# A change to a kernel

A Trainium2 kernel in raw Bass. Each change is traced through the code before it is run; then its result is given, and at the end why.

## The inputs

From the reference program:

~~~python
D_MODEL = 1024
BATCH = 1
SEQ = 256
DEPTH = 2
GRID_W = 64
CTX_LEN = 256
N_MIXERS = 2
N_POOL_LAYERS = (DEPTH + 1) // 2
N_DELTA_LAYERS = DEPTH // 2
NORM_EPS = 1e-6
POOL_WINDOWS = (2, 4, 8, 16)
N_POOL_GROUPS = 4
POOL_GROUP = D_MODEL // N_POOL_GROUPS
DN_HEADS = 8
DN_HEAD_DIM = D_MODEL // DN_HEADS
DN_CONV = 5
DN_CHUNK = 64
PEER_HEADS = 8
PEER_KEY_DIM = 256
PEER_N_KEYS = 128
PEER_N_EXPERTS = PEER_N_KEYS ** 2
PEER_TOPK = 16
PEER_BLOCK = 128
kernel_name = "hybrid_pool_deltanet_peer_dit"
_drawn_inputs = setup_inputs
def setup_inputs(seed: int = 0) -> dict:
    key = jax.random.key(seed)
    ks = jax.random.split(key, 24)
    D = D_MODEL
    f32 = jnp.float32
    nrm = lambda k, shape, s: jax.random.normal(k, shape, f32) * s
    dt = jnp.exp(jax.random.uniform(ks[13], (N_DELTA_LAYERS, 2, DN_HEADS), f32,
                                    minval=float(np.log(1e-3)), maxval=float(np.log(1e-1))))
    return {
        "x": nrm(ks[0], (BATCH, SEQ, D), 1.0),
        "c": nrm(ks[1], (BATCH, D), 1.0),
        "ctx": nrm(ks[2], (BATCH, CTX_LEN, D), 1.0),
        "c_ctx": nrm(ks[3], (D,), 1.0),
        "mod_w": nrm(ks[4], (DEPTH, D, 6 * D), 0.5 * D ** -0.5),
        "mod_b": nrm(ks[5], (DEPTH, 6 * D), 0.02),
        "norm1_g": 1.0 + nrm(ks[6], (DEPTH, D), 0.02),
        "norm2_g": 1.0 + nrm(ks[7], (DEPTH, D), 0.02),
        "pool_w": nrm(ks[8], (N_POOL_LAYERS, N_POOL_GROUPS, POOL_GROUP, POOL_GROUP), POOL_GROUP ** -0.5),
        "pool_scale": 1.0 + nrm(ks[9], (N_POOL_LAYERS, D), 0.1),
        "dn_w_in": nrm(ks[10], (N_DELTA_LAYERS, D, 4 * D + 4 * DN_HEADS), D ** -0.5),
        "dn_conv_w": nrm(ks[11], (N_DELTA_LAYERS, DN_CONV, 3 * D), DN_CONV ** -0.5),
        "dn_a_log": jnp.log(jax.random.uniform(ks[12], (N_DELTA_LAYERS, 2, DN_HEADS), f32, minval=1.0, maxval=16.0)),
        "dn_dt_bias": dt + jnp.log(-jnp.expm1(-dt)),
        "dn_norm_g": 1.0 + nrm(ks[14], (N_DELTA_LAYERS, DN_HEAD_DIM), 0.02),
        "dn_w_out": nrm(ks[15], (N_DELTA_LAYERS, D, D), D ** -0.5),
        "peer_wq": nrm(ks[16], (DEPTH, D, PEER_HEADS * PEER_KEY_DIM), D ** -0.5),
        "peer_keys": nrm(ks[17], (DEPTH, PEER_HEADS, 2, PEER_N_KEYS, PEER_KEY_DIM // 2), (PEER_KEY_DIM // 2) ** -0.5),
        "peer_u": nrm(ks[18], (DEPTH, PEER_N_EXPERTS, D), D ** -0.5),
        "peer_v": nrm(ks[19], (DEPTH, PEER_N_EXPERTS, D), 0.5),
        "final_g": 1.0 + nrm(ks[20], (D,), 0.02),
    }
def setup_inputs(seed=0):
    import zlib
    import numpy as np
    out = dict(_drawn_inputs(seed))
    spreads = {}
    factors = {'ctx': 3.055,
     'c_ctx': 4.378,
     'norm1_g': 4.146,
     'norm2_g': 3.287,
     'dn_norm_g': 8.0,
     'final_g': 2.952}
    for name, (base, spread) in spreads.items():
        noise = np.random.default_rng([zlib.crc32(name.encode()), seed]).standard_normal(out[name].shape)
        drawn = base * np.exp(spread * noise) if base else spread * noise
        out[name] = __import__('jax').numpy.asarray(drawn.astype(out[name].dtype))
    for name, factor in factors.items():
        out[name] = (out[name] * factor).astype(out[name].dtype)
    return out
~~~

## The kernel

This version passes the check below. Parts that the changes do not touch are left out, as marked.

~~~python
from contextlib import ExitStack
import numpy as np
import concourse.bass as bass
import concourse.mybir as mybir
F32 = mybir.dt.float32
F32R = mybir.dt.float32r
BF16 = mybir.dt.bfloat16
U32 = mybir.dt.uint32
I32 = mybir.dt.int32
ACT = mybir.ActivationFunctionType
ALU = mybir.AluOpType
AX = mybir.AxisListType
P = 128
D = 1024
NC = D // P
T = 256
# ... lines 17 to 21 left out
HEADS = 8
TOPK = 16
NKEYS = 128
NT = T // P
NQ = 2 * HEADS
# ... lines 27 to 29 left out
GRP = 512
N_GRP = 6 * D // GRP
FRONT_GRP = 10
MOD_TILES = (26, 30)
MOD_TRIP = 3
MOD_TILE0 = 5 * NC
NIN = 4 * NC
RING = 4
AHEAD = 2
L0 = NQ
W_IN = L0
# ... lines 41 to 44 left out
RECTS = [(lo, hi, TOPK // (lo + 1)) for lo, hi in RECTS]
PAIRS = [n for lo, hi, n in RECTS for a in range(lo, hi)]
PAIRS[8:] = [1] * 8
OFF = [sum(PAIRS[:a]) for a in range(TOPK)]
NCAND = sum(PAIRS)
TAIL = 8
NPICK = NT * HEADS * TOPK
# ... lines 52 to 57 stand in the diff
        def sb(name, shape, dt=F32):
            return ctx.enter_context(nc.sbuf_tensor(name, shape, dt))
# ... lines 60 to 64 left out
        raw_all = sb("raw", [P, RING, NC, P])
        raw = [raw_all[:, i] for i in range(RING)]
# ... lines 67 to 70 left out
        ident = sb("ident", [P, P])
# ... lines 72 to 81 left out
        g4_all = sb("g4", [P, 8 * NKEYS])
        g4 = [g4_all[:, 4 * NKEYS * i:4 * NKEYS * (i + 1)] for i in range(2)]
        flat = buf[:, :, :].rearrange("p b t -> p (b t)")
        def region(block, shape, dt=F32):
            n = int(np.prod(shape))
            if dt == BF16:
                n //= 2
            v = flat[:, block * T:block * T + n]
            if dt != F32:
                v = v.bitcast(dt)
            names = "abc"[:len(shape)]
            if len(shape) > 1:
                v = v.rearrange(f"p ({' '.join(names)}) -> p {' '.join(names)}",
                                **{c: s for c, s in zip(names[1:], shape[1:])})
            return v
# ... lines 97 to 103 left out
        res = [region(0, (NC, T)), region(116, (NC, T))]
# ... lines 105 to 180 left out
            return cc, slice(CH * cc, CH * cc + CH)
        keys = region(96, (NQ, NKEYS))
# ... lines 183 to 189 stand in the diff
        nrm_c = h_ctx = region(8, (NC, T))
        h_x = norm_out[3]
        inv_c, std_c = region(30, (T,)), region(31, (T,))
        rows_uv = [region(32 + 8 * i, (2, D)) for i in range(ROW_RING)]
        pick_hot = at(112 * T, TOPK, NCAND)
        mod_junk = region(112, (D,))
        late_tiles = [region(b, (D,)) for b in (64, 68, 72, 76, 116, 120)]
        late_sums = region(110, (MOD_TILES[1],))
# ... lines 198 to 201 left out
        pY = ctx.enter_context(nc.psum_tensor("pY", [P, 4, 512], F32))
        pS_pair = ctx.enter_context(nc.psum_tensor("pS", [P, 2, 512], F32))
        pG_pair = ctx.enter_context(nc.psum_tensor("pG", [P, 2, 512], F32))
        pS = [pS_pair[:, i] for i in range(2)]
# ... lines 206 to 215 left out
        raw_in = [sem(f"raw_in{i}") for i in range(RING)]
        hi_ready = sem("hi_ready")
        lo_ready = sem("lo_ready")
        block_done = sem("block_done")
        evacuated = sem("evacuated")
# ... lines 221 to 241 left out
        mod_ready = sem("mod_ready")
# ... lines 243 to 245 left out
        mod_tile_in = sem("mod_tile_in")
        mod_tile_used = sem("mod_tile_used")
# ... lines 248 to 259 left out
        scores_done = sem("scores_done")
        scores_read = sem("scores_read")
# ... lines 262 to 264 left out
        fin_ready = sem("fin_ready")
        y_tok = sem("y_tok")
        y_chan = sem("y_chan")
# ... lines 268 to 273 left out
        row_used = sem("row_used")
        h_tokens = sem("h_tokens")
        gated_flat = gated1[:, :, :].rearrange("p a b -> p (a b)")
# ... lines 277 to 282 stand in the diff
                return raw[j][:, :, :].rearrange("p c e -> p (c e)").rearrange("p (c e) -> p c e", c=2)
            return region(44 + 4 * j, (2, GRP))
# ... lines 285 to 346 left out
        KD = 2 * L0
        NKV = 2 * HEADS
        K2 = KD + NKV + NIN + NC
        E2 = 2 * NQ
        E3 = E2 + NKV + NIN + NC
# ... lines 352 to 369 left out
        def _(sp):
            sp.dma_start(c_vec, a["cT"]).then_inc(cvec_in, 16)
            def adaln_weights(n0, n1):
                for c in range(MOD_RING * n0, MOD_RING * n1):
                    if n0:
                        sp.wait_ge(mod_lo, c - MOD_RING + 1)
                    sp.dma_start(mod_slot(c % MOD_RING), a["mod_wT"][c]).then_inc(mod_in[c % MOD_RING], 16)
            sp.dma_start(ident[:, :], a["ident"]).then_inc(ident_in, 16)
            adaln_weights(0, 1)
            for dst, src in ((small[:, 0:DEPTH * NMOD], a["mod_bT"]),
                             (small[:, 96:96 + 2 * DEPTH * NC], a["gainT"]),
                             (pool_scale, a["pool_scaleT"])):
                sp.dma_start(dst, src).then_inc(consts_in, 16)
            sp.dma_start(res[1], a["ctxT"]).then_inc(tokens_in[0], 16)
            adaln_weights(1, 2)
            sp.dma_start(pool_w, a["pool_wT"]).then_inc(pool_w_in, 16)
            sp.dma_start(window[:, 8:16, :], a["window"][:, 8:16, :]).then_inc(window_in[0], 16)
            adaln_weights(2, 3)
            sp.dma_start(res[0], a["xT"]).then_inc(tokens_in[1], 16)
            adaln_weights(3, 4)
            sp.dma_start(window[:, 0:8, :], a["window"][:, 0:8, :]).then_inc(window_in[1], 16)
            adaln_weights(4, FRONT_GRP * RING // MOD_RING)
            def stream(k0, d0, n_blocks):
                with sp.Fori(0, n_blocks // RING) as n:
                    for j in range(RING):
# ... lines 395 to 405 stand in the diff
                    if k >= len(late_tiles):
                        sp.wait_ge(mod_tile_used, MOD_TILES[0] + k - len(late_tiles) + 1)
                    sp.dma_start(late_tiles[k % len(late_tiles)], a["mod_tiles"][MOD_TILES[0] + k]).then_inc(mod_in[k % len(late_tiles)], 16)
            def stream_conv():
                sp.wait_ge(row_used, 2 * NPICK)
                late_mods(0)
                for trip in range(1, (NKV + 3 * HEADS) // RING):
                    b = RING * trip
                    for j in range(RING):
# ... lines 415 to 426 stand in the diff
            stream(K2, L1, NQ)
            for f in range(2):
                sp.wait_ge(normed, 9 + f)
                sp.dma_start(out[:, 4 * f:4 * f + 4, :], nrm[:, 4 * f:4 * f + 4, :]).then_inc(out_done, 16)
            sp.wait_ge(out_done, 32)
        @block.scalar
        def _(act):
# ... lines 434 to 441 left out
            def norm(k, x, wait):
                wait()
                s.activation(norm_sq[k] if k < 4 else sq_c if k == 4 else sq, x, ACT.Square).then_inc(squares, 1)
                if k not in (3, 4, 5):
                    norm_root(k)
            def norm_root(k):
                act.wait_ge(mean_sq, k + 1)
                if k == 2 or k > 3:
                    act.wait_ge(normed, (1, None, k, k, k, 8)[k - 2])
                s.activation(norm_std[k] if k < 4 else std_c if k == 4 else std, norm_bank(k), ACT.Sqrt,
                             bias=eps[:, :]).then_inc(std_ready, 1)
            def split_hi(n, k0, j):
                k = RING * n + (k0 + j) if n is not None else k0 + j
                slot = (k0 + j) % RING
                rounds = (k0 + j) // RING + 1
                act.wait_ge(raw_in[slot], (n + rounds) * 16 if n is not None else 16 * rounds)
                act.wait_ge(block_done, k + 1)
                s.copy(hi[slot][:, :, :], raw[slot][:, :, :]).then_inc(hi_ready, 1)
            def h_high(src, q):
# ... lines 461 to 478 stand in the diff
                def gate_ident(i):
# ... lines 480 to 495 stand in the diff
                    act.wait_ge(dotted, n + 1)
                    s.activation(acts[:, i:i + 1], dots[:, i:i + 1], ACT.Gelu).then_inc(gate_steps, 1)
                    if i + 1 < NPICK:
                        gate_ident(i + 1)
                    act.wait_ge(gate_steps, 2 * n + 2)
                    if n >= DIAG_RING:
# ... lines 502 to 519 stand in the diff
                    if after and i == 74:
                        act.wait_ge(h_tokens, NT * (g + 1))
                        act.wait_ge(normed, 4 + g)
                        h_high(after, 0)
                        h_high(after, 1)
# ... lines 525 to 532 stand in the diff
            def mod_parts(*groups):
                for c in (RING * m + j for m in groups for j in range(RING)):
# ... lines 535 to 537 left out
                    s.copy(hi[c % RING][:, :, :].rearrange("p c e -> p (c e)"), mod_slot(c % MOD_RING).rearrange("p c e -> p (c e)")).then_inc(mod_hi, 1)
            def mod_rows(*groups):
                for m in groups:
                    act.wait_ge(mod_done, m * RING + RING + MOD_RING)
                    s.copy(row[m % 2], pS[m % 2][0:4, :]).then_inc(row_ready, 1)
            def to_sbuf(k, *groups):
                for w in groups:
                    act.wait_ge(z_mm, 4 * k + w + 1)
                    s.copy(z_tok[1 - k][:, w].rearrange("p r c -> p (r c)"), pY[:, w, :]).then_inc(z_sb, 1)
            act.wait_ge(silu_done, 1)
            cs = small[:, 128:128 + 2 * NC].rearrange("p (c b) -> p c b", b=2)
            s.copy(c_parts[:, :, 0:2], cs).then_inc(c_hi, 1)
# ... lines 550 to 552 left out
            s.activation(norm_sq[0], res[1], ACT.Square).then_inc(squares, 1)
# ... lines 554 to 590 left out
            def conv_blocks(k0, e0, w0, dst, nb, after=(None, None)):
                def centre(n, i):
                    for j in range(RING):
                        b = k0 + RING * i + j
                        split_hi(n, k0 + RING * i, j + AHEAD)
                        act.wait_ge(block_done, RING * n + (b + 1 + RING))
                        s.activation(dst[:, bass.ds(RING * n + (RING * i + j), 1), :], pY[:, j, 0:T].unsqueeze(1), ACT.Copy,
                                     scale=cw[:, 2, bass.ds(RING * n + (w0 + RING * i + j), 1)]).then_inc(tap_first, 1)
                def gate(n, i):
                    act.wait_ge(evacuated, RING * n + (2 + e0 + RING * i + RING))
                    x = dst[:, bass.ds(RING * n + RING * i, RING), :]
                    s.activation(x, x, ACT.Silu).then_inc(silu_c, 1)
                for i in range(2):
# ... lines 604 to 606 left out
                    if after[i]:
                        after[i]()
                with act.Fori(0, nb // RING - 2) as n:
# ... lines 610 to 612 left out
            KZ, EZ = KD + NKV + 3 * HEADS, E2 + NKV + 3 * HEADS
            def early_z(j):
                act.wait_ge(block_done, KZ + j + 1 + RING)
# ... lines 616 to 622 stand in the diff
                h_high(nrm, q)
            s.activation(k_sq[0], conv_c[:, 0:HEADS], ACT.Square).then_inc(l2_sq, 1)
# ... lines 625 to 710 left out
            for f in range(2):
                act.wait_ge(o_norm, f + 1)
                s.copy(h_hi[:, 4 * f:4 * f + 4, :], o_ch[:, 4 * f:4 * f + 4, :]).then_inc(h_hi_ready, 1)
            def square(c0, c1):
                s.activation(sq[:, c0:c1, :], res[0][:, c0:c1, :], ACT.Square).then_inc(squares, 1)
# ... lines 716 to 722 left out
            norm_root(6)
            for f in range(2):
                act.wait_ge(normed, 6 + f + 1)
                for c in range(4 * f, 4 * f + 4):
                    i = s.activation(h_hi[:, c, :], nrm[:, c, :], ACT.Identity, bias=mods[:, 1, 3 * NC + c, 0:1])
# ... lines 728 to 734 stand in the diff
        def _(ve):
            v = nc.vector
# ... lines 737 to 740 left out
            v.memset(mark[:, 13:14], 0.0).then_inc(lo_ready, RING)
            def mods_add(L, c0, c1, cols):
                v.tensor_tensor(mods[:, L, c0:c1], cols.rearrange("p (a b) -> p a b", b=2),
                                small[:, L * NMOD + c0:L * NMOD + c1].unsqueeze(2).to_broadcast([P, c1 - c0, 2]),
                                ALU.add).then_inc(mod_ready, 1)
            def mods_scale(L, sub):
                scale = mods[:, L, (3 * sub + 1) * NC:(3 * sub + 2) * NC]
                g = small[:, 96 + (2 * L + sub) * NC:96 + (2 * L + sub + 1) * NC]
                link(v.scalar_tensor_tensor(scale, scale, 1.0, g.unsqueeze(2).to_broadcast([P, NC, 2]), ALU.add, ALU.mult))
            def front_mods(k, s0, s1):
                ve.wait_ge(mods_T, 8 * s1)
                mods_add(0, s0 * NC, s1 * NC, pG[0][:, 16 * s0:16 * s1])
                ve.wait_ge(mod_ready, k + 1)
# ... lines 754 to 777 left out
            def norm_ctx(part):
# ... lines 779 to 783 left out
                else:
                    for c in (2 * part - 4, 2 * part - 3):
                        ins = v.tensor_scalar(nrm_c[:, c, :], hn_c[:, c, :], mods[:, 1, NC + c, 1:2], mods[:, 1, c, 1:2], ALU.mult, ALU.add)
                    if part == 5:
                        ins.then_inc(normed, 1)
            def norm(k, x, layer, sub, which):
                ve.wait_ge(std_ready, k + 1)
                link(v.reciprocal(inv_std, std))
                link(v.tensor_tensor(hn, x, inv_std.unsqueeze(1).to_broadcast([P, NC, T]), ALU.mult))
                for c in range(NC):
# ... lines 794 to 806 stand in the diff
                for c in range(c0, c1):
                    ve.wait_ge(pool_mm, 4 * (1 - which) + c // 2 + 1)
                    i = v.scalar_tensor_tensor(res[which][:, c, :], y_chunk(c), mods[:, 0, 2 * NC + c, which:which + 1],
                                               res[which][:, c, :], ALU.mult, ALU.add)
# ... lines 811 to 820 left out
            v.tensor_tensor(both_parts, ident[0:4, 0:2], ident[0:4, 2:4], ALU.add).then_inc(c_lo, 1)
# ... lines 822 to 845 left out
            def split_lo(n, k0, j):
                k = RING * n + (k0 + j) if n is not None else k0 + j
                slot = (k0 + j) % RING
                ve.wait_ge(hi_ready, k + 1)
                v.tensor_tensor(lo[slot][:, :, :], raw[slot][:, :, :], hi[slot][:, :, :].bitcast(F32), ALU.subtract).then_inc(lo_ready, 1)
# ... lines 851 to 889 left out
                    v.tensor_copy(top[0][:, n], best)
                    link(v.tensor_copy(top_idx[:, n], idx))
# ... lines 892 to 901 stand in the diff
                        link(v.tensor_copy(first, val[:, u, 0:1]))
                        v.tensor_tensor(val[:, u], val[:, u], first.to_broadcast([P, TOPK]), ALU.subtract).then_inc(exp_in, 1)
                    elif i == 1:
                        for lo_, hi_, nb in RECTS:
                            o = cand[:, OFF[lo_]:OFF[lo_] + (hi_ - lo_) * nb].rearrange("p (a b) -> p a b", b=nb)
                            ins = v.scalar_tensor_tensor(o, top[2][:, u, lo_:hi_].unsqueeze(2).to_broadcast([P, hi_ - lo_, nb]), float(NKEYS),
                                                         top[3][:, u, 0:nb].unsqueeze(1).to_broadcast([P, hi_ - lo_, nb]), ALU.mult, ALU.add)
                        ch.mark(ins)
                    elif i == 2:
                        link(v.tensor_tensor(pick_hot, pos[:, u].unsqueeze(2).to_broadcast([P, TOPK, NCAND]),
                                             iota[:, :].unsqueeze(1).to_broadcast([P, TOPK, NCAND]), ALU.is_equal))
                    elif i == 3:
                        link(v.tensor_tensor(pick_hot, pick_hot, cand.unsqueeze(1).to_broadcast([P, TOPK, NCAND]), ALU.mult))
                    elif i == 4:
                        link(v.tensor_reduce(pick, pick_hot, AX.X, ALU.add))
                        v.tensor_copy(expert[:, TOPK * u:TOPK * u + TOPK], pick).then_inc(picked, 1)
                    else:
                        ve.wait_ge(exp_done, u0 + u + 1)
# ... lines 920 to 926 stand in the diff
                def dot(i):
                    n = n0 + i
                    x = rows_uv[n % ROW_RING][:, 0]
                    if i % (NPICK // NT) == 0:
                        ve.wait_ge(h_tokens, NT * g + NT * i // NPICK + 1)
                    ve.wait_ge(row_in[n % ROW_RING], 16 * (n // ROW_RING + 1))
                    v.scalar_tensor_tensor(x, h_tok[NT * i // NPICK], 1.0, x, ALU.mult, ALU.mult, accum_out=dots[:, i:i + 1]).then_inc(dotted, 1)
                def mod_dot(n, which, units):
                    if which == 0:
                        ve.wait_ge(mod_tile_in, 16 * (n + 1))
                    acc = mod_sums[:, 2 * n + which:2 * n + which + 1]
                    if which:
                        v.scalar_tensor_tensor(mod_tile, mod_tile, 1.0, c_rows[:, which], ALU.mult, ALU.mult, accum_out=acc).then_inc(mod_tile_used, 1)
# ... lines 940 to 966 stand in the diff
                        h_low(g + 1, after)
                    if g == 0 and r in (9, 10, 14, 15) and i // TOPK > 2:
# ... lines 969 to 983 stand in the diff
                    ve.wait_ge(h_hi_ready, 2 * k + q + 1)
                    v.tensor_tensor(h_lo[:, c, :], src[:, c, :], h_hi[:, c, :].bitcast(F32), ALU.subtract).then_inc(h_split, 4)
            h_low(0, nrm)
            v.memset(mark[:, 7:8], 0.0).then_inc(normed, 1)
            for j in range(AHEAD):
                split_lo(None, 0, j)
# ... lines 990 to 997 stand in the diff
                    ch.loop(n, 2 * RING * 3)
                    for j in range(2 * RING):
                        ve.wait_ge(tap_first, 2 * RING * n + (c0 + j + 1))
                        for i in (0, 1, 3, 4):
                            t0, t1 = max(0, 2 - i), min(T, T + 2 - i)
                            o = dst[:, bass.ds(2 * RING * n + j, 1), t0:t1].rearrange("p o t -> p (o t)")
                            ins = v.scalar_tensor_tensor(o, pY[:, j % RING, t0 + i - 2:t1 + i - 2], cw[:, i, bass.ds(2 * RING * n + (w0 + j), 1)],
# ... lines 1005 to 1007 left out
                        ins.then_inc(evacuated, 1)
                        if j % RING < MOD_TRIP:
                            k = MOD_TRIP * (j // RING) + j % RING
                            ve.wait_ge(mod_in[k], 16 * n + 16 * (front_rounds + c0 // (2 * RING) + 1))
                            v.scalar_tensor_tensor(late_tiles[k], late_tiles[k], 1.0, c_late, ALU.mult, ALU.mult,
                                                   accum_out=late_sums[:, bass.ds(2 * MOD_TRIP * n + (MOD_TRIP * c0 // RING + k), 1)]).then_inc(mod_tile_used, 1)
# ... lines 1014 to 1075 left out
            def scan_update(b, st, q):
# ... lines 1077 to 1081 left out
                for d in range(2):
                    cc, _ = half(st, d)
# ... lines 1084 to 1254 left out
            ve.wait_ge(lo_ready, KD + NKV + NIN + AHEAD + RING)
# ... lines 1256 to 1258 left out
            for j in range(NC):
                split_lo(None, KD + NKV + NIN, j + AHEAD)
                ve.wait_ge(block_done, KD + NKV + NIN + j + 1 + RING)
                x = res[0][:, j, :]
                v.scalar_tensor_tensor(x, pS[j % 2][:, 0:T], gate1[:, j:j + 1], x, ALU.mult, ALU.add).then_inc(evacuated, 1)
                ve.wait_ge(evacuated, E3 - NC + 2 + j + 1)
# ... lines 1265 to 1273 left out
            for f in range(2):
                ve.wait_ge(h_hi_ready, 2 * 5 + f + 1)
                for c in range(4 * f, 4 * f + 4):
                    v.scalar_tensor_tensor(h_lo[:, c, :], nrm[:, c, :], mods[:, 1, 3 * NC + c, 0:1], h_hi[:, c, :].bitcast(F32),
# ... lines 1278 to 1288 stand in the diff
            for f in range(2):
                c = slice(4 * f, 4 * f + 4)
                v.tensor_tensor(nrm[:, c, :], hn[:, c, :], inv_std.unsqueeze(1).to_broadcast([P, 4, T]), ALU.mult).then_inc(normed, 1)
        @block.gpsimd
        def _(pool):
# ... lines 1294 to 1301 left out
            def keys_of(layer, split):
                pool.wait_ge(h_split, NC * split)
                pool.dma_start(keys, a["keysT"][layer]).then_inc(keys_in, 16)
            def gather_rows(g, table):
                for i in range(NPICK):
                    n = NPICK * g + i
                    if i % TOPK == 0:
                        pool.wait_ge(picked, NT * HEADS * g + i // TOPK + 1)
                    if n >= ROW_RING:
                        pool.wait_ge(row_used, n - ROW_RING + 1)
                    g_.indirect_dma_start(rows_uv[n % ROW_RING].rearrange("p a d -> p (a d)"), None, table,
                                          bass.IndirectOffsetOnAxis(expert[:, i:i + 1].bitcast(U32), 0)).then_inc(row_in[n % ROW_RING], 16)
# ... lines 1314 to 1355 left out
        def _(pe):
            t_ = nc.tensor
# ... lines 1358 to 1382 left out
            def norm(k):
                pe.wait_ge(squares, k + 1)
                pe.wait_ge(std_ready, k)
                for c in range(NC):
                    mm = t_.matmul(norm_bank(k), ones_mean, (norm_sq[k] if k < 4 else sq_c if k == 4 else sq)[:, c, :],
                                   start=(c == 0), stop=(c == NC - 1))
                mm.then_inc(mean_sq, 1)
            def pool_project(k):
                which = 1 - k
# ... lines 1392 to 1431 left out
            def s_block(n, k0, e0, j, out, banks, split=None):
                slot = (k0 + j) % RING
                pe.wait_ge(lo_ready, RING * n + (k0 + j + 1 + RING) if n is not None else k0 + j + 1 + RING)
                pe.wait_ge(evacuated, RING * n + (e0 + j + 3 - banks) if n is not None else e0 + j + 3 - banks)
                for c in range(NC):
                    if split is not None:
                        pe.wait_ge(h_split, NC * split + c + 1)
                    t_.matmul(out, hi[slot][:, c, :], h_hi[:, c, :], start=(c == 0), stop=False)
                    t_.matmul(out, hi[slot][:, c, :], h_lo[:, c, :], start=False, stop=False)
                    mm = t_.matmul(out, lo[slot][:, c, :], h_hi[:, c, :], start=False, stop=(c == NC - 1))
                mm.then_inc(block_done, 1)
                return mm
# ... lines 1444 to 1451 left out
            def y_transposed(g):
                pe.wait_ge(y_tok, 3 * (g + 1))
                for c in range(NC):
                    for r in range(NT):
                        bank = (pS, pG)[c // 4][c // 2 % 2] if g == 1 else pY[:, c // 2]
                        mm = t_.transpose(bank[:, (c % 2) * T + r * P:(c % 2) * T + (r + 1) * P],
                                          ytok[:, r, c * P:(c + 1) * P], ident[:, :])
                    if g == 2 and c % 2:
# ... lines 1460 to 1499 stand in the diff
                    pe.wait_ge(diag_ready, n + 1)
                    if g < 2 and r and k == 0:
                        pe.wait_ge(std_ready, 4 + g)
                    for hf in range(2):
                        mm = t_.matmul(pY[:, 2 * r + hf, :], diags[:, i % DIAG_RING], rows_uv[n % ROW_RING][:, 1, GRP * hf:GRP * hf + GRP],
# ... lines 1505 to 1516 stand in the diff
            pool_project(1)
            sparse_peer(0, 0, 0, 0)
            sparse_peer(1, L0, NQ, 1)
            def ab_project(k):
                for r in range(NT):
                    for c in range(NC):
                        mm = t_.matmul(pG[1][:, (2 * k + r) * 32:(2 * k + r + 1) * 32], (nrm if k else h_ctx)[:, c, r * P:(r + 1) * P], w_ab[:, c, :],
                                       start=(c == 0), stop=(c == NC - 1), skip_group_check=True)
                mm.then_inc(ab_mm, 1)
            pe.wait_ge(y_tok, 6)
# ... lines 1527 to 1577 left out
            def scan_ds(b, st, q):
# ... lines 1579 to 1583 left out
                if ph:
                    pe.wait_ge(att, b - 1)
                    pe.wait_ge(qg, 2 * (b - 1))
                    for hh in range(4):
# ... lines 1588 to 1590 left out
                        for d in range(2):
                            _, r = half(st, d)
# ... lines 1593 to 1596 left out
                for hh in range(4):
                    for d in range(2):
                        _, r = half(st, d)
# ... lines 1600 to 1690 left out
            def levels(b, ph, tiles):
# ... lines 1692 to 1717 left out
                for q in range(2):
# ... lines 1719 to 1725 left out
                    for d in range(2):
                        for hh in range(4):
                            for st in range(2):
                                _, r = half(st, d)
# ... lines 1730 to 1813 left out
        "mod_tiles": f(np.concatenate([x["mod_w"][0][:, MOD_TILE0 * P:], x["mod_w"][1]], 1).T.reshape(-1, P, NC, P).transpose(0, 1, 3, 2).reshape(-1, P, D)),
# ... lines 1815 to 1833 left out
~~~

## The check

Each version is built for the chip and then run in the instruction-level simulator with its race detector on. The run must end, and the outputs must be finite and agree with the reference within bounds. A version can fail by a data race, a semaphore race, a deadlock, NaN or inf, wrong values, a read of memory that it has not written, or a refusal by the build. The simulator fills memory that was never written with NaN and refuses most reads of bytes that still belong to an earlier tile.

## Change 1, to the kernel above

~~~diff
--- before.py
+++ after.py
@@ -52,6 +52,8 @@
 ROW_RING = 6
 DIAG_RING = 4
 QUEUED = 4
+def q_pick(j):
+    return TOPK * (HEADS - 1 + j // 2) + 22 + 4 * (j % 2)
 def build(nc, a, out):
     ctx = ExitStack()
     with ctx:
@@ -183,7 +185,8 @@
         rt = region(108, (1024,))
         top_idx = region(105, (NT * HEADS, 3 * TOPK))
         top = [region(104, (NT * HEADS, TOPK))] + [top_idx[:, :, q * TOPK:(q + 1) * TOPK] for q in (2, 0, 1)]
-        qT = [g4_all[:, T * i:T * i + T] for i in range(RING)]
+        qT_ctx = [g4_all[:, T * i:T * i + T] for i in range(RING)]
+        qT = [qT_ctx, [region(8 + i, (T,)) for i in range(RING)], qT_ctx]
         sc = region(80, (NT * HEADS, 2 * NKEYS))
         ytok = region(16, (NT, D))
         sq_c = hn_c = region(16, (NC, T))
@@ -277,6 +280,8 @@
         c_rows = gated_flat.rearrange("p (b d) -> p b d", b=2)
         mod_tile = g4_all[:, :]
         mod_sums = gT[:, :]
+        q_bank = [lambda j: pS[j % 2], lambda j: pY[:, 0], lambda j: pS[j % 2]]
+        score_bank = [lambda h: pY[:, 2 + h % 2], lambda h: pY[:, 1], lambda h: pY[:, 2 + h % 2]]
         h_tok = [x[:, :, :].rearrange("p a b -> p (a b)") for x in (pG_pair, pS_pair)]
         def mod_slot(j):
             if j < RING:
@@ -395,11 +400,6 @@
                         sp.wait_ge(lo_ready, RING * n + (k0 + j + 1))
                         sp.dma_start(raw[j][:, :, :], a["blocks"][bass.ds(RING * n + (d0 + j), 1)]
                                      .rearrange("o p c e -> p (o c) e")).then_inc(raw_in[j], 16)
-            def stream_mods():
-                sp.wait_ge(scores_done, HEADS)
-                with sp.Fori(0, MOD_TILES[0]) as i:
-                    sp.wait_ge(mod_tile_used, i)
-                    sp.dma_start(mod_tile, a["mod_tiles"][bass.ds(i, 1)].rearrange("o p d -> p (o d)")).then_inc(mod_tile_in, 16)
             def late_mods(trip):
                 for j in range(MOD_TRIP):
                     k = MOD_TRIP * trip + j
@@ -415,12 +415,22 @@
                         sp.wait_ge(lo_ready, KD + b + j + 1)
                         sp.dma_start(raw[j][:, :, :], a["blocks"][(W_IN + HEADS + b if b < NKV else W_IN + b - NKV) + j]).then_inc(raw_in[j], 16)
                     late_mods(trip)
+            def peer_stream():
+                sp.wait_ge(scores_done, HEADS)
+                loads = [(3 * TOPK + TOPK * (n // 2) + 6 + 5 * (n % 2), 0, n) for n in range(MOD_TILES[0])]
+                loads += [(q_pick(j - RING - AHEAD), 1, j) for j in range(RING + AHEAD, NQ + RING)]
+                loads += [(0, 1, j) for j in range(RING, RING + AHEAD)]
+                for _, kind, k in sorted(loads):
+                    if kind:
+                        sp.wait_ge(lo_ready, L0 + k + 1)
+                        sp.dma_start(raw[k % RING][:, :, :], a["blocks"][k if k < NQ else W_IN + HEADS + k - NQ]).then_inc(raw_in[k % RING], 16)
+                    else:
+                        sp.wait_ge(mod_tile_used, k)
+                        sp.dma_start(mod_tile, a["mod_tiles"][k]).then_inc(mod_tile_in, 16)
             sp.wait_ge(mod_lo, FRONT_GRP * RING)
             stream(0, 0, NQ)
             stream(L0, 0, RING)
-            stream_mods()
-            stream(L0 + RING, RING, NQ - RING)
-            stream(KD, W_IN + HEADS, RING)
+            peer_stream()
             stream_conv()
             stream(KD + NKV + 3 * HEADS, W_IN + 3 * HEADS, HEADS)
             stream(KD + NKV + NIN, W_OUT, NC)
@@ -461,18 +471,18 @@
                 s.copy(h_hi[:, 4 * q:4 * q + 4, :], src[:, 4 * q:4 * q + 4, :]).then_inc(h_hi_ready, 1)
             def sparse_peer(g, k0, after=None):
                 val = top[0].rearrange("p u k -> p (u k)")
-                def q_high(j):
-                    if j < NQ or after:
-                        split_hi(None, k0, j)
-                def q_out(j):
-                    act.wait_ge(block_done, k0 + j + 1 + RING)
+                def q_high(g, j):
+                    if j < NQ or g < 2:
+                        split_hi(None, (0, L0, K2)[g], j)
+                def q_out(g, j):
+                    act.wait_ge(block_done, (0, L0, K2)[g] + j + 1 + RING)
                     if j >= RING:
                         act.wait_ge(scores_done, HEADS * g + (j - RING) // 2 + 1)
-                    s.copy(qT[j % RING], pS[j % 2][:, 0:T]).then_inc(evacuated, 1)
-                def scores_out(h):
+                    s.copy(qT[g][j % RING], q_bank[g](j)[:, 0:T]).then_inc(evacuated, 1)
+                def scores_out(g, h):
                     act.wait_ge(scores_done, HEADS * g + h + 1)
-                    s.copy(sc.rearrange("p (r u) k -> p r u k", r=NT)[:, :, h], pY[:, 2 + h % 2].rearrange("p (r k) -> p r k", r=NT)).then_inc(scores_read, 1)
-                def gate_exp(u):
+                    s.copy(sc.rearrange("p (r u) k -> p r u k", r=NT)[:, :, h], score_bank[g](h).rearrange("p (r k) -> p r k", r=NT)).then_inc(scores_read, 1)
+                def gate_exp(g, u):
                     act.wait_ge(exp_in, NT * HEADS * g + u + 1)
                     s.activation(top[0][:, u], top[0][:, u], ACT.Exp).then_inc(exp_done, 1)
                     preload(ACT.Gelu)
@@ -480,16 +490,15 @@
                     if i % TOPK == 0:
                         act.wait_ge(gates_ready, NT * HEADS * g + i // TOPK + 1)
                     s.activation(gate_id[:, i % DIAG_RING], ident[:, :], ACT.Copy, scale=val[:, i:i + 1]).then_inc(gate_steps, 1)
-                if g == 1:
-                    act.wait_ge(mod_tile_used, MOD_TILES[0])
-                if g:
+                if g == 2:
                     act.wait_ge(picked, NT * HEADS * g)
-                for j in range(QUEUED):
-                    q_high(j + AHEAD)
-                    q_out(j)
-                    if j % 2:
-                        scores_out(j // 2)
-                gate_exp(0)
+                if g != 1:
+                    for j in range(QUEUED):
+                        q_high(g, j + AHEAD)
+                        q_out(g, j)
+                        if j % 2:
+                            scores_out(g, j // 2)
+                    gate_exp(g, 0)
                 gate_ident(0)
                 for i in range(NPICK):
                     n = NPICK * g + i
@@ -502,18 +511,30 @@
                         act.wait_ge(row_used, n - DIAG_RING + 1)
                     s.activation(diags[:, i % DIAG_RING], gate_id[:, i % DIAG_RING], ACT.Copy, scale=acts[:, i:i + 1]).then_inc(diag_ready, 1)
                     j = QUEUED + i // 4
-                    if j < NQ and i % 4 == 1:
-                        q_high(j + AHEAD)
-                    if j < NQ and i % 4 == 2:
-                        q_out(j)
-                    if i % 8 == 0 and 0 < i <= 4 * (NQ - QUEUED):
-                        scores_out(QUEUED // 2 + i // 8 - 1)
+                    if g != 1 and j < NQ and i % 4 == 1:
+                        q_high(g, j + AHEAD)
+                    if g != 1 and j < NQ and i % 4 == 2:
+                        q_out(g, j)
+                    if g != 1 and i % 8 == 0 and 0 < i <= 4 * (NQ - QUEUED):
+                        scores_out(g, QUEUED // 2 + i // 8 - 1)
+                    for j in range(NQ):
+                        if g == 0 and i == q_pick(j):
+                            q_high(1, j + AHEAD)
+                        if g == 0 and i == q_pick(j) + 1:
+                            q_out(1, j)
+                        if g == 0 and j % 2 and i == q_pick(j) + 3:
+                            scores_out(1, j // 2)
                     if i % TOPK == 5 and i + TOPK < NPICK:
-                        gate_exp(i // TOPK + 1)
+                        gate_exp(g, i // TOPK + 1)
+                    elif g == 0 and i == NPICK - TOPK + 5:
+                        gate_exp(1, 0)
+                    if g == 1 and i == 8:
+                        act.wait_ge(row_used, NPICK)
+                        s.copy(ytok[:, 1, 0:GRP], pY[:, 2, :]).then_inc(y_tok, 1)
                     if g == 0 and i == 10:
                         norm(3, res[0], lambda: act.wait_ge(res_ready, 3))
-                    if g == 1 and i == 10:
-                        norm(4, res[1], lambda: act.wait_ge(fin_ready, 1))
+                    if g == 1 and i == 2 * TOPK:
+                        norm(4, res[1], lambda: act.wait_ge(fin_ready, 2))
                     if after and i == 61:
                         norm_root(3 + g)
                         preload(ACT.Gelu)
@@ -525,8 +546,9 @@
                     if i == NPICK // 2 + DIAG_RING:
                         act.wait_ge(row_used, NPICK * g + NPICK // 2)
                         s.copy(ytok[:, 0, :], pY[:, 0:2, :].rearrange("p a b -> p (a b)")).then_inc(y_tok, 1)
-                act.wait_ge(row_used, NPICK * (g + 1))
-                s.copy(ytok[:, 1, 0:GRP], pY[:, 2, :]).then_inc(y_tok, 1)
+                if g:
+                    act.wait_ge(row_used, NPICK * (g + 1))
+                    s.copy(ytok[:, 1, 0:GRP], pY[:, 2, :]).then_inc(y_tok, 1)
             def init():
                 for j in range(AHEAD):
                     split_hi(None, 0, j)
@@ -616,7 +638,7 @@
                 s.copy(zs[:, j:j + 1, :], pS[j % 2][:, 0:T].unsqueeze(1)).then_inc(evacuated, 1)
             act.wait_ge(consts2_in, 16 * 7)
             conv_blocks(KD, E2, HEADS, conv_c, NKV,
-                        (lambda: norm(5, res[0], lambda: act.wait_ge(fin_ready, 2)), lambda: norm_root(5)))
+                        (lambda: norm(5, res[0], lambda: act.wait_ge(fin_ready, 3)), lambda: norm_root(5)))
             act.wait_ge(silu_c, NKV // RING)
             act.wait_ge(normed, 6)
             for q in range(2):
@@ -728,7 +750,7 @@
                 i.then_inc(h_hi_ready, 1)
             sparse_peer(2, K2)
             for q in range(4):
-                act.wait_ge(fin_ready, 3 + q)
+                act.wait_ge(fin_ready, 4 + q)
                 square(2 * q, 2 * q + 2)
             norm_root(7)
         @block.vector
@@ -794,13 +816,15 @@
                     ins = v.tensor_scalar(nrm[:, c, :], hn[:, c, :], mods[:, layer, (3 * sub + 1) * NC + c, which:which + 1],
                                           mods[:, layer, 3 * sub * NC + c, which:which + 1], ALU.mult, ALU.add)
                 ins.then_inc(normed, 1)
-            def add_branch(k, x, ps_of, layer, sec, which, signal):
-                for c in range(NC):
+            def add_branch(x, ps_of, layer, sec, which, signal, c0=0, c1=NC):
+                for c in range(c0, c1):
                     i = v.scalar_tensor_tensor(x[:, c, :], ps_of(c), mods[:, layer, sec * NC + c, which:which + 1],
                                                x[:, c, :], ALU.mult, ALU.add)
                 i.then_inc(signal, 1)
             def y_moved(c):
                 return (pS, pG)[c // 4][c // 2 % 2][:, (c % 2) * T:(c % 2) * T + T]
+            def y_half(c):
+                return pS[c // 2 % 2][:, (c % 2) * T:(c % 2) * T + T]
             def y_chunk(c):
                 return pY[:, c // 2, (c % 2) * T:(c % 2) * T + T]
             def add_pooled(which, c0, c1):
@@ -892,10 +916,10 @@
             def sparse_peer(g, k0, after=None):
                 val, pos = top[0], top[1]
                 u0, n0 = NT * HEADS * g, NPICK * g
-                def q_low(j):
-                    if j < NQ or after:
-                        split_lo(None, k0, j)
-                def pick_step(u, i):
+                def q_low(g, j):
+                    if j < NQ or g < 2:
+                        split_lo(None, (0, L0, K2)[g], j)
+                def pick_step(u, i, u0=u0):
                     first, total = rt[:, 512:513], rt[:, 528:529]
                     cand, pick = rt[:, 768:768 + NCAND], rt[:, 832:832 + TOPK]
                     if i == 0:
@@ -920,7 +944,7 @@
                         link(v.tensor_reduce(first, val[:, u], AX.X, ALU.add))
                         link(v.reciprocal(total, first))
                         v.tensor_tensor(val[:, u], val[:, u], total.to_broadcast([P, TOPK]), ALU.mult).then_inc(gates_ready, 1)
-                def route(u, part):
+                def route(u, part, g=g):
                     if part == 0:
                         ve.wait_ge(scores_read, HEADS * g + u % HEADS + 1)
                     route_unit(rt, u, part)
@@ -940,27 +964,47 @@
                     else:
                         ve.wait_ge(picked, u0 + min(units, NT * HEADS))
                         v.scalar_tensor_tensor(mod_junk, mod_tile, 1.0, c_rows[:, which], ALU.mult, ALU.mult, accum_out=acc)
-                for j in range(AHEAD):
-                    q_low(j + AHEAD)
-                    if g == 1 and j == 1:
-                        ve.wait_ge(y_chan, 1)
-                        add_branch(2, res[1], y_chunk, 0, 5, 1, fin_ready)
-                for part in range(4):
-                    route(0, part)
-                for i in range(6):
-                    pick_step(0, i)
-                for j in range(AHEAD, QUEUED):
-                    q_low(j + AHEAD)
+                if g != 1:
+                    for j in range(AHEAD):
+                        q_low(g, j + AHEAD)
+                    for part in range(4):
+                        route(0, part)
+                    for i in range(6):
+                        pick_step(0, i)
+                    for j in range(AHEAD, QUEUED):
+                        q_low(g, j + AHEAD)
                 for i in range(NPICK):
                     dot(i)
                     u, r = i // TOPK + 1, i % TOPK
-                    if QUEUED + i // 4 < NQ and i % 4 == 1:
-                        q_low(QUEUED + i // 4 + AHEAD)
+                    if g != 1 and QUEUED + i // 4 < NQ and i % 4 == 1:
+                        q_low(g, QUEUED + i // 4 + AHEAD)
+                    for j in range(NQ):
+                        if g == 0 and i == q_pick(j):
+                            q_low(1, j + AHEAD)
                     if u < NT * HEADS and r < 4:
                         route(u, r)
-                    if u < NT * HEADS and 4 <= r < 8:
+                    elif g == 0 and r < 4:
+                        route(0, r, 1)
+                    if 4 <= r < 8:
                         for k in ((0, 1), (2,), (3,), (4, 5))[r - 4]:
-                            pick_step(u, k)
+                            if u < NT * HEADS:
+                                pick_step(u, k)
+                            elif g == 0:
+                                pick_step(0, k, NT * HEADS)
+                    if g == 1 and i == 9:
+                        ve.wait_ge(row_used, NPICK)
+                        v.tensor_copy(ytok[:, 1, GRP:], pY[:, 3, :]).then_inc(y_tok, 1)
+                    if g == 1 and i == 10:
+                        nt = MOD_TILES[0]
+                        ve.wait_ge(mod_tile_used, nt)
+                        mods_add(0, 5 * NC, 6 * NC, mod_sums[:, 0:2 * NC])
+                        mods_add(1, 0, nt - NC, mod_sums[:, 2 * NC:2 * nt])
+                        ve.wait_ge(mod_ready, 5)
+                        mods_scale(1, 0)
+                    if g == 1 and i in (12, 15):
+                        q = (i - 12) // 3
+                        ve.wait_ge(y_chan, q + 1)
+                        add_branch(res[1], y_half, 0, 5, 1, fin_ready, 4 * q, 4 * q + 4)
                     if after and 62 <= i < 68:
                         (norm_x, norm_ctx)[g](i - 62)
                     if after and i == 76:
@@ -969,15 +1013,9 @@
                         if i == 3 * TOPK + 9:
                             ve.wait_ge(c_rows_in, 32)
                         mod_dot(2 * (i // TOPK - 3) + r // 12, (r - 9) % 5, u + 1)
-                if g == 0:
-                    nt = MOD_TILES[0]
-                    ve.wait_ge(mod_tile_used, nt)
-                    mods_add(0, 5 * NC, 6 * NC, mod_sums[:, 0:2 * NC])
-                    mods_add(1, 0, nt - NC, mod_sums[:, 2 * NC:2 * nt])
-                    ve.wait_ge(mod_ready, 5)
-                    mods_scale(1, 0)
-                ve.wait_ge(row_used, NPICK * (g + 1))
-                v.tensor_copy(ytok[:, 1, GRP:], pY[:, 3, :]).then_inc(y_tok, 1)
+                if g:
+                    ve.wait_ge(row_used, NPICK * (g + 1))
+                    v.tensor_copy(ytok[:, 1, GRP:], pY[:, 3, :]).then_inc(y_tok, 1)
             def h_low(k, src):
                 for q in range(2):
                     c = slice(4 * q, 4 * q + 4)
@@ -990,8 +1028,8 @@
             add_pooled(0, 0, NC)
             sparse_peer(0, 0, h_x)
             sparse_peer(1, L0, h_ctx)
-            ve.wait_ge(y_chan, 2)
-            add_branch(3, res[0], y_moved, 0, 5, 0, fin_ready)
+            ve.wait_ge(y_chan, 3)
+            add_branch(res[0], y_moved, 0, 5, 0, fin_ready)
             front_rounds = FRONT_GRP * RING // MOD_RING
             def conv_section(c0, w0, dst, nb):
                 with ve.Fori(0, nb // (2 * RING)) as n:
@@ -1278,11 +1316,11 @@
                                            ALU.add, ALU.subtract).then_inc(h_split, 1)
             sparse_peer(2, K2)
             for q in range(4):
-                ve.wait_ge(y_chan, 3 + q)
+                ve.wait_ge(y_chan, 4 + q)
                 for c in (2 * q, 2 * q + 1):
                     i = v.scalar_tensor_tensor(res[0][:, c, :], y_chunk(c), mods[:, 1, 5 * NC + c, 0:1], res[0][:, c, :], ALU.mult, ALU.add)
                 i.then_inc(fin_ready, 1)
-            ve.wait_ge(fin_ready, 6)
+            ve.wait_ge(fin_ready, 7)
             link(v.tensor_tensor(hn, res[0], fin_g2[:, :].unsqueeze(2).to_broadcast([P, NC, T]), ALU.mult))
             ve.wait_ge(std_ready, 8)
             link(v.reciprocal(inv_std, std))
@@ -1460,40 +1498,52 @@
                         mm.then_inc(y_chan, 1)
                 if g < 2:
                     mm.then_inc(y_chan, 1)
+            def ctx_transposed(q):
+                pe.wait_ge(y_tok, 3)
+                if q:
+                    pe.wait_ge(fin_ready, 1)
+                for c in range(4 * q, 4 * q + 4):
+                    for r in range(NT):
+                        mm = t_.transpose(pS[c // 2 % 2][:, (c % 2) * T + r * P:(c % 2) * T + (r + 1) * P], ytok[:, r, c * P:(c + 1) * P], ident[:, :])
+                mm.then_inc(y_chan, 1)
             def sparse_peer(g, k0, e0, split):
-                def q_block(j):
-                    s_block(None, k0, e0, j, pS[j % 2][:, 0:T], 2, None if j else split)
-                def scores(h):
+                def q_block(g, j):
+                    s_block(None, (0, L0, K2)[g], (0, NQ, E3)[g], j, q_bank[g](j)[:, 0:T], 1 if g == 1 else 2, None if j else (0, 1, 5)[g])
+                def scores(g, h):
+                    e0 = (0, NQ, E3)[g]
                     if h == 0:
                         pe.wait_ge(keys_in, (16, 16, 32)[g])
                         if g == 0:
                             pe.wait_ge(res_ready, 3)
-                        if g == 1:
-                            pe.wait_ge(fin_ready, 1)
                     pe.wait_ge(evacuated, 2 + e0 + 2 * h + 2)
+                    if g == 1 and h:
+                        pe.wait_ge(scores_read, HEADS * g + h)
                     if h > 1:
                         pe.wait_ge(scores_read, HEADS * g + h - 1)
                     for r in range(NT):
                         for k in range(2):
-                            mm = t_.matmul(pY[:, 2 + h % 2, (2 * r + k) * P:(2 * r + k + 1) * P], qT[(2 * h + k) % RING][:, r * P:(r + 1) * P],
+                            mm = t_.matmul(score_bank[g](h)[:, (2 * r + k) * P:(2 * r + k + 1) * P], qT[g][(2 * h + k) % RING][:, r * P:(r + 1) * P],
                                            keys[:, 2 * h + k, :], start=True, stop=True, skip_group_check=True)
                     mm.then_inc(scores_done, 1)
-                def transposed_h(r):
-                    if r:
+                def transposed_h(g, r):
+                    if g == 1 and r:
+                        pe.wait_ge(fin_ready, 2)
+                    elif r:
                         pe.wait_ge(evacuated, 2 + e0 + NQ)
                     for c in range(NC):
                         for k, h in enumerate((h_hi, h_lo)):
                             mm = t_.matmul(h_tok[r][:, c * P:(c + 1) * P], h[:, c, r * P:(r + 1) * P].bitcast(F32), ident[:, :],
                                            start=(k == 0), stop=(k == 1), skip_group_check=True)
                     mm.then_inc(h_tokens, 1)
-                for j in range(QUEUED):
-                    q_block(j)
-                    if g == 1 and j == 0:
-                        y_transposed(0)
-                    if j % 2:
-                        scores(j // 2)
-                    if j == 1:
-                        transposed_h(0)
+                if g != 1:
+                    for j in range(QUEUED):
+                        q_block(g, j)
+                        if j % 2:
+                            scores(g, j // 2)
+                        if j == 1:
+                            transposed_h(g, 0)
+                else:
+                    pe.wait_ge(scores_read, 2 * HEADS)
                 for i in range(NPICK):
                     n = NPICK * g + i
                     r, k = divmod(i, NPICK // NT)
@@ -1505,12 +1555,24 @@
                                        start=(k == 0), stop=(k == NPICK // NT - 1), skip_group_check=True)
                     mm.then_inc(row_used, 1)
                     j = QUEUED + i // 4
-                    if j < NQ and i % 4 == 1:
-                        q_block(j)
-                    if j < NQ and i % 8 == 7:
-                        scores(j // 2)
-                    if i == 4 * (NQ - QUEUED) + 4:
-                        transposed_h(1)
+                    if g != 1 and j < NQ and i % 4 == 1:
+                        q_block(g, j)
+                    if g != 1 and j < NQ and i % 8 == 7:
+                        scores(g, j // 2)
+                    if g != 1 and i == 4 * (NQ - QUEUED) + 4:
+                        transposed_h(g, 1)
+                    if g == 0 and i == NPICK // 2 + 4:
+                        pe.wait_ge(y_tok, 1)
+                        transposed_h(1, 0)
+                    for j in range(NQ):
+                        if g == 0 and i == q_pick(j):
+                            q_block(1, j)
+                        if g == 0 and j % 2 and i == q_pick(j) + 2:
+                            scores(1, j // 2)
+                    if g == 1 and i in (10, 13):
+                        ctx_transposed((i - 10) // 3)
+                    if g == 1 and i == TOPK + 4:
+                        transposed_h(1, 1)
                     if g < 2 and i == 60:
                         pe.wait_ge(scores_read, HEADS * (g + 1))
                         norm(3 + g)
~~~

### Trace

1. The hunks in order:
   - `q_pick(j)` gives a pick index in the first pass.
   - `qT[1]` moves to blocks 8..11.
   - `q_bank[1]` is `pY[:, 0]` and `score_bank[1]` is `pY[:, 1]`.
   - SP merges the mod tiles and weight blocks in `peer_stream`.
   - ACT runs pass 1's q and score copies inside pass 0, adds `gate_exp(1, 0)`, moves the first `ytok[:, 1]` copy to pass 1 `i == 8`, and moves norm 4 to `i == 32`.
   - `fin_ready` and `y_chan` thresholds rise by one.
   - VectorE gains splits, routing of pass 1's unit 0, late mods, and two half `add_branch` calls through `pS`.
   - PE gains `ctx_transposed`, the early `transposed_h(1, 0)`, and pass 1's q blocks and scores.

2. Constants: NPICK = 2·8·16 = 256, so `r` turns 1 at i = 128. `q_pick` gives 134, 138, 150, ..., 246, 250. The latest attached action is `scores_out(1, 7)` at 253, below 256. All 16 blocks and 8 heads are therefore issued.

3. Weight stream. The first loads after `scores_done >= 8` are j = 4, 5, needing `lo_ready` 21 and 22. VectorE starts that count at 4, and pass 0 splits blocks 16 and 17 at i = 41 and 45, giving 21 and 22. Load j = 6 has key 134 and needs 23, supplied by `q_low(1, 2)` at i = 134. Load j = 19 has key `q_pick(13)` = 234 and needs 36, which is the split of block 31 at 234. DRAM indices are `k` up to 15, then `W_IN + HEADS + k - NQ`, matching the removed streams.

4. Can SP block a mod tile that VectorE needs first? Near 134 the sorted order is tile 10 (134), block 6 (134), block 7 (138), tile 11 (139). Tile 10 waits for ten used tiles, reached at i = 127. VectorE waits for tile 10 at 137. Block 7 needs the split at 138, which precedes VectorE's wait for tile 11 at 142. The next pair, tile 12 and block 8, both have key 150 and need events at 143 and 150. The last tile, 25, has key 48+192+11 = 251, needs the use at 250 and is waited for at 254. There is no cycle.

5. Is the slot being split free? `split_hi` for block 18 at 134 waits `block_done >= 19`, meaning block 14 is done. For block 33 at 250 the threshold is 34, meaning block 29 (j = 13) is done; that ran at 234+. `split_lo` follows `hi_ready`, and `s_block` waits for its own `lo_ready`.

6. `pY[0]` and `pY[1]` hold token half 0 until ACT copies them at i = 132. PE waits `y_tok >= 1` there before its first q block at 134. The next q block waits `evacuated >= 18 + j`; the total before j = 0 is 2+16 = 18, so one bank suffices. `scores(1, h)` waits `evacuated >= 20 + 2h` and, for h > 0, `scores_read >= 8 + h`. Peer accumulation at this time is in banks 2 and 3. Pass 1 waits `scores_read >= 16` before writing banks 0 and 1, and ACT's q copies precede that increment.

7. Does PE `transposed_h(1, 0)` at i = 132 read the new h without a wait on `h_split`? ACT rewrites `h_hi` at 74, and VectorE writes `h_lo` at 76. PE has waited `diag_ready >= 133`, which ACT raises after `dotted >= 133`, and both come later in those queues. The Trainium skill gives ScalarE and VectorE strict FIFO queues, and an increment on an engine instruction fires at completion. Both writes are behind PE. The `pG` target was last read by dot 127, covered by the same chain.

8. `qT[1]` in blocks 8..11 overlaps `nrm_c`, first written in pass 1 at i >= 62, after all pass 1 scores. Slot reuse waits `scores_done >= 8 + (j-4)//2 + 1`. If `h_x` lies there, its reads end at 76. The remaining allocation lines are left out. `qT_ctx` shares `mod_tile`; pass 1 no longer uses it, while pass 2 comes after the 26 tiles.

9. `sc` reuse: `scores_out(1, h)` runs at i = 16(8+h)+13 and writes units h and 8+h. Unit 8+h was routed during i//16 = 7+h, and ACT's `dotted` wait covers that read. For h = 7, i = 253 writes units 7 and 15, with unit 15 routed at 224..227.

10. Unit 0 of pass 1: routing at 240..243 waits `scores_read >= 9`, supplied at ACT 141. `pick_step` step 0 at 244 gives `exp_in` 17. ACT at 245 waits for 17 and gives `exp_done` 17, which VectorE wants at 247. Its `u0 = 16` argument makes that threshold right. `picked` 17 releases the pass 1 gather, and old `expert` columns 0..15 were consumed long before. `mod_junk` at 249 still waits only for 16 picks, but it overwrites `pick_hot` after the linked reduce whose result `expert` reads, and in VectorE FIFO order. The body of `link` is left out.

11. Delayed ctx branch. ACT i = 8 and VectorE i = 9 wait `row_used >= 256` and bring `y_tok` to 3. PE at i = 10 transposes half 0 into `pS`, giving `y_chan` 1. VectorE at 12 consumes it, giving `fin_ready` 1. PE at 13 needs dot 13, issued after that add, then `fin_ready` 1, and gives `y_chan` 2. VectorE at 15 gives `fin_ready` 2. PE at 20 waits 2 before overwriting `pS` with `h_tok[1]`, needed by dots only at 128. `h_tokens` becomes 4 before ACT wants it at 74.

12. Scratch overlap of `ytok` and `sq_c`, both at blocks 16..23: ACT writes squares at i = 32 after `fin_ready` 2, so both transposes have read `ytok`. PE's norm at 60 precedes the next `ytok` write at 132. Its bank is left out; `pY[2]` and `pY[3]` are empty after `y_tok` 3.

13. Late mods at pass 1 i = 10: `mod_tile_used` reached 26 at pass 0 i = 255. `mod_ready >= 5` orders the additions before the branch at 12, and norm 4's parts start at 62.

14. Final counts. `y_tok` is 1, 3, 4, 6, 7, 9. `y_chan` is 1, 2 for ctx, 3 for x, then 4..7. `fin_ready` is the same, matching waits 3, 4 + q and 7. `picked >= 32` at pass 2 matches two passes.

15. The riskiest access is PE's early read of `h_hi` and `h_lo` at i = 132; `pe.wait_ge(diag_ready, n + 1)` closes it through ACT's `dotted` wait. The residual risk is the hidden occupants of blocks 8..11. No fault follows from the printed lines, so a pass is forecast.

Verdict before the run: it passes the check (chance of passing: 85 in 100).

### Result

The version passed the check.

## Why change 1 passed

A near version failed with a data race:

~~~text
RaceCondition: Single-core race (core 0)
WRITE(g4) without proper synchronization with prior op WRITE(g4) that updates mod_tile_in to 176, but this WRITE only waited on mod_tile_in >= 160. The prior op is SDMA packets on HWDGE queue of SP (qSPDynamicHW) engines 0,1,2,3,4,5,6,7,8,9,10,11,12,13,14,15 (#82 on engine 0).
Prior Instruction I-217 :  SP DMACopy wait:S[mod_tile_used]>=10 out=[dt.float32@g4_set:[[1024, 128], [1, 1024]]] in=[dt.float32@in_mod_tiles_set+1310720:[[1024, 128], [1, 1024]]] queue=qSPDynamicHW mode=Copy oob_is_err=True cce_op=AluOpType.bypass single_packet=False ant_dge_precooked=True  update:S[mod_tile_in]+=16
[cut]
~~~

From that version to this one:

~~~diff
--- before.py
+++ after.py
@@ -186,5 +186,6 @@
         top_idx = region(105, (NT * HEADS, 3 * TOPK))
         top = [region(104, (NT * HEADS, TOPK))] + [top_idx[:, :, q * TOPK:(q + 1) * TOPK] for q in (2, 0, 1)]
-        qT = [g4_all[:, T * i:T * i + T] for i in range(RING)]
+        qT_ctx = [g4_all[:, T * i:T * i + T] for i in range(RING)]
+        qT = [qT_ctx, [region(8 + i, (T,)) for i in range(RING)], qT_ctx]
         sc = region(80, (NT * HEADS, 2 * NKEYS))
         ytok = region(16, (NT, D))
@@ -478,5 +479,5 @@
                     if j >= RING:
                         act.wait_ge(scores_done, HEADS * g + (j - RING) // 2 + 1)
-                    s.copy(qT[j % RING], q_bank[g](j)[:, 0:T]).then_inc(evacuated, 1)
+                    s.copy(qT[g][j % RING], q_bank[g](j)[:, 0:T]).then_inc(evacuated, 1)
                 def scores_out(g, h):
                     act.wait_ge(scores_done, HEADS * g + h + 1)
@@ -1522,5 +1523,5 @@
                     for r in range(NT):
                         for k in range(2):
-                            mm = t_.matmul(score_bank[g](h)[:, (2 * r + k) * P:(2 * r + k + 1) * P], qT[(2 * h + k) % RING][:, r * P:(r + 1) * P],
+                            mm = t_.matmul(score_bank[g](h)[:, (2 * r + k) * P:(2 * r + k + 1) * P], qT[g][(2 * h + k) % RING][:, r * P:(r + 1) * P],
                                            keys[:, 2 * h + k, :], start=True, stop=True, skip_group_check=True)
                     mm.then_inc(scores_done, 1)
~~~

Pass 1's query blocks now run inside pass 0, while SP still fills `mod_tile = g4_all[:, :]` and VectorE dots it. The easiest break was the query staging. The passing version puts it elsewhere with `qT = [qT_ctx, [region(8 + i, (T,)) for i in range(RING)], qT_ctx]`.

In the near version `s.copy(qT[j % RING], ...)` wrote quarters of `g4_all` for pass 1 as well. The message's prior DMA waits for `mod_tile_used` >= 10 and raises `mod_tile_in` to 176 = 16·11, so it loads tile 10. Ten tiles are used at i = 127, and VectorE waits for tile 10 only at i = 137. ACT's first early `q_out` is at i = 135. By then its chain through `dotted` covers only tile 9, that is `mod_tile_in` >= 160, the number in the message. The second write is cut from the message, so ACT's copy is the likely one. Nothing orders it with the DMA.

The deciding rule comes from the message: a write to `g4` that follows a DMA into the same bytes must be synchronized with that DMA's completion, for example by a wait on its increment or through a chain such as `mod_tile_used`. In the kernel before the change, ACT's `act.wait_ge(mod_tile_used, MOD_TILES[0])` ahead of pass 1 gave that protection. The change deletes it, and the move to blocks 8 to 11 makes it unnecessary.

On a chip. No chip run of this version is shown, and a pass in the simulator leaves that open.

The trace in hindsight. The forecast was right. Step 8 decided it: it places `qT[1]` in blocks 8..11 and notes that `qT_ctx` shares `mod_tile`, which pass 1 no longer uses. It treats this briefly, and step 15 ranks the early `h_hi`/`h_lo` read as riskier, though the near version broke at the staging. Recounted and holding: ten tiles used at i = 127 and tile 10 waited for at 137, and `h_tokens` 4. Steps 8, 10 and 12 leaned partly on left-out lines: the occupants of blocks 8..11, the body of `link`, and norm 4's bank. The pass settles those doubts for the checker's run only.

To carry over. When work of a later phase is moved into an earlier one and a phase-wide wait is deleted, list every buffer that wait protected, aliases such as `qT` and `mod_tile` in `g4_all` included, and compare the moved write with the DMA's completion count at that point.
